# A change to a kernel

A Trainium2 kernel in raw Bass. Each change is traced through the code before it is run; then its result is given, and at the end why.

## The inputs

From the reference program:

~~~python
D_MODEL = 1024
BATCH = 1
SEQ = 512
DEPTH = 1
CHUNK = 64
Q_BLOCK = 128
N_BRANCH = 3
ATTN_HEADS = 8
ATTN_HEAD_DIM = 64
ATTN_WIDTH = ATTN_HEADS * ATTN_HEAD_DIM
POOL_WINDOWS = (2, 4, 8, 16)
POOL_GROUPS = 4
POOL_WIDTH = 512
POOL_GROUP_DIM = POOL_WIDTH // POOL_GROUPS
CONV_WIDTH = 512
CONV_K = 3
FFN_HIDDEN = -(-(8 * D_MODEL) // (3 * 256)) * 256
RMS_EPS = 1e-6
NEG_INF = -1e30
IN_SPLITS = (ATTN_WIDTH, ATTN_WIDTH, ATTN_WIDTH, ATTN_HEADS, POOL_WIDTH,
             CONV_WIDTH, CONV_WIDTH, CONV_WIDTH, N_BRANCH * D_MODEL)
IN_COLS = sum(IN_SPLITS)
IN_SPLIT_POINTS = tuple(int(p) for p in np.cumsum(IN_SPLITS)[:-1])
kernel_name = "hybrid_fox_pool_shortconv_gated_block"
_drawn_inputs = setup_inputs
def setup_inputs(seed: int = 0) -> dict:
    key = jax.random.key(seed)
    ks = jax.random.split(key, 18)
    f32 = jnp.float32
    def nrm(k, shape, fan_in):
        return jax.random.normal(k, shape, f32) * (fan_in ** -0.5)
    return {
        "x": jax.random.normal(ks[0], (BATCH, SEQ, D_MODEL), f32),
        "attn_norm": 1.0 + 0.05 * jax.random.normal(ks[1], (DEPTH, D_MODEL), f32),
        "w_in": nrm(ks[2], (DEPTH, D_MODEL, IN_COLS), D_MODEL),
        "b_forget": jax.random.uniform(ks[3], (DEPTH, ATTN_HEADS), f32, 1.0, 4.0),
        "b_gate": 0.1 * jax.random.normal(ks[4], (DEPTH, N_BRANCH * D_MODEL), f32),
        "w_proj_attn": nrm(ks[5], (DEPTH, ATTN_WIDTH, D_MODEL), ATTN_WIDTH),
        "pool_w": nrm(ks[6], (DEPTH, POOL_GROUPS, POOL_GROUP_DIM, POOL_GROUP_DIM), POOL_GROUP_DIM),
        "pool_scale": 1.0 + 0.1 * jax.random.normal(ks[7], (DEPTH, POOL_WIDTH), f32),
        "w_proj_pool": nrm(ks[8], (DEPTH, POOL_WIDTH, D_MODEL), POOL_WIDTH),
        "conv_w": nrm(ks[9], (DEPTH, CONV_K, CONV_WIDTH), CONV_K),
        "w_proj_conv": nrm(ks[10], (DEPTH, CONV_WIDTH, D_MODEL), CONV_WIDTH),
        "w_out": nrm(ks[11], (DEPTH, D_MODEL, D_MODEL), D_MODEL),
        "ffn_norm": 1.0 + 0.05 * jax.random.normal(ks[12], (DEPTH, D_MODEL), f32),
        "w_gate_up": nrm(ks[13], (DEPTH, D_MODEL, 2 * FFN_HIDDEN), D_MODEL),
        "w_down": nrm(ks[14], (DEPTH, FFN_HIDDEN, D_MODEL), FFN_HIDDEN),
        "final_norm": 1.0 + 0.05 * jax.random.normal(ks[15], (D_MODEL,), f32),
    }
def setup_inputs(seed=0):
    import zlib
    import numpy as np
    out = dict(_drawn_inputs(seed))
    spreads = {}
    factors = {}
    for name, (base, spread) in spreads.items():
        noise = np.random.default_rng([zlib.crc32(name.encode()), seed]).standard_normal(out[name].shape)
        drawn = base * np.exp(spread * noise) if base else spread * noise
        out[name] = __import__('jax').numpy.asarray(drawn.astype(out[name].dtype))
    for name, factor in factors.items():
        out[name] = (out[name] * factor).astype(out[name].dtype)
    return out
~~~

## The kernel

This version passes the check below. Parts that the changes do not touch are left out, as marked.

~~~python
from contextlib import ExitStack
import concourse.bass as bass
from concourse import mybir
ALU = mybir.AluOpType
ACT = mybir.ActivationFunctionType
F32 = mybir.dt.float32
F32R = mybir.dt.float32r
I32 = mybir.dt.int32
AX_X = mybir.AxisListType.X
P = 128
SLOTS = 3
UB = 8
EPS = 1e-6
NEG_INF = -1e30
STAGES = [("norm", 1, 0), ("front", 1, 9), ("pair", 4, 5), ("mix", 1, 6), ("rounds", 1, 90),
          ("out", 1, 8),
          ("ffn_first", 1, 2), ("ffn_head", 1, 6), ("turns", 1, 105),
          ("ffn_last", 1, 6), ("down", 1, 77)]
# ... lines 19 to 21 left out
LATER = ("out", "ffn_first", "ffn_head", "turns")
# ... lines 23 to 25 left out
LAST_STAGES = ("ffn_last", "down")
RAISED = {
    "free0": dict(front=1, pair=2, mix=1, out=2, ffn_first=1, ffn_head=1, ffn_last=1),
    "free1": dict(front=1, pair=2, mix=1, out=2, ffn_first=1, ffn_head=1, ffn_last=1),
    "free2": dict(front=1, pair=1, mix=1, out=2, ffn_head=1, ffn_last=1),
    "free3": dict(front=1, pair=5, mix=1, out=2, ffn_head=1, ffn_last=1),
    "free4": dict(front=2, pair=4, mix=2, out=2, ffn_head=1, ffn_last=1),
    "free5": dict(front=3, pair=4, mix=1, out=2, ffn_head=1, ffn_last=1),
    "free6": dict(front=2, pair=4, mix=1, out=2, ffn_first=1),
    "free7": dict(norm=1, front=2, pair=1, out=2),
    "full0": dict(norm=2, out=2, down=1), "full1": dict(norm=2, out=2),
    "full2": dict(norm=2, out=2, down=3),
    "full3": dict(norm=2, pair=5, out=1, down=1),
    "full4": dict(pair=4, out=2, down=2),
    "full5": dict(front=2, pair=4, out=2, down=1),
    "full6": dict(front=1, pair=4, out=2, ffn_first=1, down=2),
    "full7": dict(norm=1, front=1, pair=1, out=1),
# ... lines 43 to 52 stand in the diff
    first = 0
    for s, times, units in STAGES:
        if s == name:
            return first, units
        first += times * units
def count(what, stage, i, k):
    before = 0
    for s, times, _ in STAGES:
        if s == stage:
            return before + i * RAISED[what].get(s, 0) + k
        before += times * RAISED[what].get(s, 0)
# ... lines 64 to 74 left out
def hybrid_block(nc, x, attn_norm, w_in, b_forget, b_gate, w_proj_attn, pool_w, pool_scale,
# ... lines 76 to 78 left out
    S, D = x.shape
# ... lines 80 to 83 left out
    TB, DB, WB, FB = S // P, D // P, AW // P, FH // P
    POOL_WINDOWS = (2, 4, 8, 16)
    PAD = max(POOL_WINDOWS)
    SCALE = float(HD) ** -0.5
# ... lines 88 to 94 left out
    V_ATTN, V_FFN, V_GATE = 0, DB, 2 * DB
    V_SCALE = V_GATE + 3 * DB
    V_CONV = V_SCALE + WB
    N_VECS = V_CONV + conv_k * WB
    with ExitStack() as ctx:
        def sb(name, shape, dt=F32):
            return ctx.enter_context(nc.sbuf_tensor(name, shape, dt))
        def sem(name):
            return ctx.enter_context(nc.semaphore(name))
        operands = sb("operands", [P, (DB + FB) * 2 * S + S], F32R)
        big_y = sb("big_y", [P, DB * S])
# ... lines 106 to 108 left out
        big_x = sb("big_x", [P, DB * S])
# ... lines 110 to 130 left out
        x2_kept = nc.dram_tensor("x2_kept", [S, D], F32, kind="Internal").ap()
# ... lines 132 to 136 left out
        vecs = sb("vecs", [P, N_VECS])
# ... lines 138 to 141 left out
        stat = sb("stat", [P, 64])
# ... lines 143 to 151 left out
        H_HI, H_LO = opnd(0, DB)
# ... lines 153 to 168 left out
        PAIR, V_BANK = S // 2, 4
# ... lines 170 to 172 left out
        def half_rows(a):
            return slice(a * HD, (a + 1) * HD)
        def values(i, a, j):
            at = (2 * i + a) * S + j * P
            return sums_lo[:, at:at + P]
        def value_parts(t, low):
# ... lines 179 to 185 stand in the diff
        def value_rows(t):
            return banks[V_BANK + t][:].rearrange("p (i a c) -> p i a c", i=WB, c=HD)
        def pt_at(j):
            return PT_AT[j] + (P if j == TB - 1 else 0)
        def opd(at, index, n=S):
            return operands[:, bass.ds(at + index * S, n)]
# ... lines 192 to 203 left out
        def two(tile, step):
            return tile.rearrange("p (s c) -> p s c", c=TW)[:, 0:step + 1:step, :]
# ... lines 206 to 227 left out
        HALF = D // 2
# ... lines 229 to 248 left out
        TURNS_AT, TURN_SLOT = stage_of("turns")[0], stage_of("turns")[0] % SLOTS
# ... lines 250 to 273 left out
        def gate_bias(br, block):
            return vecs[:, V_GATE + br * DB + block:V_GATE + br * DB + block + 1]
# ... lines 276 to 281 left out
        F_LOW, F_COLS, F_ROWS = 32, 40, ((0, 0), (1, 0), (0, 2), (1, 2))
        vec_rows = work[0:N_VECS, PAD + 5 * S:PAD + 5 * S + P]
        pw_raw = big_y[:, 0:4 * P]
# ... lines 285 to 287 left out
        f_hi, f_lo = [big_y[r:r + H, F_AT:F_AT + S] for r in (0, F_LOW)]
        RSTD, DIAG = big_y[:, 0:S], big_y[:, S:2 * S]
# ... lines 290 to 294 left out
        NU = stage_of("down")[0]
        U_2, U_3, U_4 = NU + 2 * R, NU + 5 * R, NU + 6 * R
        AB, DB_, FB_, EB = (2, 3), (6, 7), (4, 5), (0, 1)
        SPARE, SPARE_AT = 2 * SLOTS, 2 * DB * S - D
# ... lines 299 to 304 left out
        SS_OUT, SS_DOWN, SS_LAST = 48, 56, 20
# ... lines 306 to 313 left out
        def tok(buf, t, c):
            return buf[:, t * D + c * HALF:t * D + (c + 1) * HALF]
        final_g = work[:, FG * S:FG * S + D]
        banks = [ctx.enter_context(nc.psum_tensor(f"bank{b}", [P, S], F32)) for b in range(8)]
        x_in = [sem(f"x_in{t}") for t in range(TB)]
# ... lines 319 to 330 left out
        full = [sem(f"full{b}") for b in range(8)]
        free = [sem(f"free{b}") for b in range(8)]
        op_hi, op_lo = sem("op_hi"), sem("op_lo")
        scalar_tile, vector_tile = sem("scalar_tile"), sem("vector_tile")
        row_max, exp_done, probs = sem("row_max"), sem("exp_done"), sem("probs")
        v_lo_part = sem("v_lo_part")
        vector_step = sem("vector_step")
        consts = sem("consts")
        pool_w_hi, pool_w_lo = sem("pool_w_hi"), sem("pool_w_lo")
        stored = sem("stored")
        x2_done, x2_square, x2_var = sem("x2_done"), sem("x2_square"), sem("x2_var")
        x2_rstd, out_left, out_right = sem("x2_rstd"), sem("out_left"), sem("out_right")
# ... lines 343 to 348 stand in the diff
        hid2_hi, hid2_lo = sem("hid2_hi"), sem("hid2_lo")
        hid3_hi, hid3_lo = sem("hid3_hi"), sem("hid3_lo")
        summed = sem("summed")
        added = sem("added")
        sums_done, sums_hi_done, sums_lo_done = sem("sums_done"), sem("sums_hi_done"), sem("sums_lo_done")
        weight_summed = sem("weight_summed")
        kept, posted, gates = sem("kept"), sem("posted"), sem("gates")
# ... lines 356 to 368 left out
        def wait_full(eng, b, stage, i, k):
            eng.wait_ge(full[b], count(f"full{b}", stage, i, k))
        def wait_unit(eng, stage, i, j):
            eng.wait_ge(used, unit(stage, i, j)[0] + 1)
        def wait_free(eng, b, stage, i, k):
            eng.wait_ge(free[b], count(f"free{b}", stage, i, k))
        block = ctx.enter_context(nc.Block())
        @block.sync
        def _(sp):
            def load(stage, i, j, halves, width=P):
# ... lines 379 to 384 left out
                elif stage == "ffn_last" and j < SLOTS:
                    v, part, sums = ((-2, F22, 3), (-1, F21, 4), (-1, F22, 4))[j]
                    v += len(TURNS)
                    sp.wait_ge(w_lo, turn_part(v, part) + 1)
                    sp.wait_ge(turn_summed, 4 * v + sums)
                    sp.sem_inc(loads_begun, 1)
                elif not (stage == "front" and n < SLOTS):
# ... lines 392 to 406 left out
            def load_x(t):
                sp.dma_start(big_x[:, t * D:(t + 1) * D], x[t * P:(t + 1) * P, :]
                             ).then_inc(x_in[t], 16)
            load_x(0)
            load_x(1)
            for src, at in ((attn_norm, V_ATTN), (ffn_norm, V_FFN), (b_gate, V_GATE),
# ... lines 413 to 427 left out
            wait_full(sp, 3, "norm", 0, 2)
# ... lines 429 to 554 left out
        def _(pool):
# ... lines 556 to 576 left out
            for n, (a, row) in enumerate(F_ROWS):
                r = (1 - a) * HD + row
                nc.gpsimd.tensor_tensor(stat[:, F_COLS + n:F_COLS + n + 1], ident[:, r:r + 1],
                                        ident[:, r + 1:r + 2], ALU.add).then_inc(f_consts, 1)
# ... lines 581 to 583 left out
            for t in range(TB):
                root(t, x1_var, x1_rstd)
            pool.wait_ge(f_rows, 4)
            pool.wait_ge(vector_tile, count("vector_tile", "front", 0, 2))
            for i in range(WB):
                if i > 0:
                    pool.wait_ge(full[6], count("full6", "pair", i - 1, 2))
                for a in range(2):
                    h, at = 2 * i + a, (1 - a) * HD
                    f_pair = big_y[h:h + F_LOW + 1:F_LOW, F_AT:F_AT + S]
# ... lines 594 to 604 left out
        def _(pe):
# ... lines 606 to 626 left out
            def whole(b, stage, i, j, k, hi, lo):
                s = unit_ready(stage, i, j)
                begin(b, stage, i, k)
                mm = product(b, s, [(c, c) for c in range(UB)], hi, lo, True, True)
                mm.then_inc(used, 1)
            pe.wait_ge(consts, 4)
# ... lines 633 to 639 stand in the diff
                tr = turn(t, k + 4)
                if t % 2:
                    tr.then_inc(full[k], 1)
            def value_block(k, tiles):
                j, n = k // 2, k % 2
                s = unit("front", 0, j)[1]
                w = slice(n * HALF, (n + 1) * HALF)
                for t in tiles:
# ... lines 648 to 651 left out
                    nc.tensor.matmul(to, op(H_HI + at, P), whi[:, s, w], start=k == 0, stop=False)
                    nc.tensor.matmul(to, op(H_HI + at, P), wlo[:, s, w], start=False, stop=False)
                    mm = nc.tensor.matmul(to, op(H_LO + at, P), whi[:, s, w], start=False,
# ... lines 655 to 659 left out
            def early_block(k):
# ... lines 661 to 665 left out
                for t in range(2):
                    if k == 0:
                        begin(V_BANK + t, "front", 0, 1)
                    nc.tensor.matmul(banks[V_BANK + t][:], op(H_HI + at[t], P), whi[:, s, w],
                                     start=k == 0, stop=False)
                pe.wait_ge(*((first_lo, 1) if k == 0 else (w_lo, n + 1)))
                for t in range(2):
                    nc.tensor.matmul(banks[V_BANK + t][:], op(H_HI + at[t], P), wlo[:, s, w],
                                     start=False, stop=False)
                pe.wait_ge(token_lo, k + 1)
                for t in range(2):
                    nc.tensor.matmul(banks[V_BANK + t][:], op(H_LO + at[t], P), whi[:, s, w],
                                     start=False, stop=False)
# ... lines 679 to 696 stand in the diff
                    turn_pair(t, k)
            value_block(5, (1,))
            for j in range(3):
                token_block(2 * j, 1)
                token_block(2 * j + 1, 1).then_inc(used, 1)
            unit_ready("front", 0, 3)
# ... lines 703 to 705 left out
            def pool_map(g):
# ... lines 707 to 715 left out
                nc.tensor.matmul(banks[b][:], op(PW_LO)[:, w], op(dh), start=False, stop=True
                                 ).then_inc(full[b], 1)
            def pool_in(g):
                b, use = POOL_IN[g]
                whole(b, "front", 0, VALUE_UNITS + g, use, H_HI, H_LO)
# ... lines 721 to 728 left out
            for k in range(DB):
                w = whi[:, s, k * P:(k + 1) * P]
                nc.tensor.matmul(banks[F_BANK][:], w, op(H_HI + k * S), start=(k == 0), stop=False)
                mm = nc.tensor.matmul(banks[F_BANK][:], w, op(H_LO + k * S), start=False,
# ... lines 733 to 736 left out
            for i in range(WB):
                whole(0, "pair", i, 0, 1, H_HI, H_LO)
                whole(1, "pair", i, 1, 1, H_HI, H_LO)
                s = unit_ready("pair", i, 2)
                begin(2, "pair", i, 1)
                product(2, s, [(c, c) for c in range(6)], H_HI, H_LO, True, False)
# ... lines 743 to 746 left out
                for a in range(2):
                    if a == 1:
                        product(2, s, [(6, 6)], H_HI, H_LO, False, False)
                    for b in range(TB):
# ... lines 751 to 755 left out
                        nc.tensor.matmul(dst, op(Q2[a] + b * P, P), op(K2[a], n),
                                         start=False, stop=True).then_inc(full[3 + b], 1)
                product(2, s, [(7, 7)], H_HI, H_LO, False, True
                        ).then_inc(used, 1)
                whole(0, "pair", i, 3, 2, H_HI, H_LO)
                def turn_probs(a):
                    pe.wait_ge(probs, count("probs", "pair", i, a + 1))
                    for j in range(TB):
                        begin(3 + j, "pair", i, 3 + a)
                        for b in range(j, TB):
                            at = a * L_COLS + L_AT[b] + j * P
                            tr = nc.tensor.transpose(banks[3 + j][:, b * P:(b + 1) * P],
                                                     big_y[:, at:at + P], ident[:])
                        tr.then_inc(full[3 + j], 1)
                s = unit_ready("pair", i, 4)
                begin(1, "pair", i, 2)
                product(1, s, [(c, c) for c in range(4)], H_HI, H_LO, True, False)
                turn_probs(0)
                product(1, s, [(c, c) for c in range(4, 6)], H_HI, H_LO, False, False)
                turn_probs(1)
                product(1, s, [(c, c) for c in range(6, 8)], H_HI, H_LO, False, True
                        ).then_inc(used, 1)
                for a, b, k in ((0, 7, 1), (1, 3, 5)):
# ... lines 779 to 789 left out
                    mm.then_inc(full[b], 1)
# ... lines 791 to 828 left out
            def project_part(r, j, m):
                br = ROUNDS[r][1]
                pe.wait_ge(w_lo, weight_part(r, j) + 1)
                if r == 0:
                    if m == 0:
                        pe.wait_ge(op_lo, count("op_lo", "pair", 3, 3))
                        wait_free(pe, YIELDS[0], "mix", 0, 1)
# ... lines 836 to 848 left out
            for r in range(len(ROUNDS)):
                a, b, d = TRIO[r % 2]
                if r == 0:
                    for x in (a, b, d):
                        wait_free(pe, x, "mix", 0, 1)
                elif r == 1:
                    wait_free(pe, a, "mix", 0, 2)
                    wait_free(pe, b, "mix", 0, 1)
                    wait_free(pe, d, "mix", 0, 1)
# ... lines 858 to 888 left out
            def turn_x1(c):
                for t in range(TB):
                    wait_free(pe, 4 * c + t, "out", 0, 1)
                for m in range(4 * c, 4 * c + 4):
                    for t in range(TB):
                        tr = nc.tensor.transpose(banks[m][:, t * P:(t + 1) * P],
                                                 big_x[:, t * D + m * P:t * D + (m + 1) * P],
                                                 ident[:])
                    tr.then_inc(full[m], 1)
            for j in range(8):
# ... lines 899 to 910 left out
                for t in range(TB):
# ... lines 912 to 917 left out
                    if n == 3 and t < TB - 1:
                        mm.then_inc(full[4 * c + t], 1)
# ... lines 920 to 938 left out
            pe.wait_ge(vector_tile, count("vector_tile", "ffn_first", 0, 1))
# ... lines 940 to 942 left out
            nc.tensor.matmul(banks[6][:], ones_r[:], diag_r[:, S:2 * S], start=False, stop=True
                             ).then_inc(full[6], 1)
# ... lines 945 to 985 left out
            for v in range(len(TURNS)):
                a, b, d = TRIO2[v % 2]
                if v == 0:
                    for x in (a, b):
                        wait_free(pe, x, "ffn_head", 0, 1)
                    wait_free(pe, d, "ffn_first", 0, 1)
                elif v == 1:
                    wait_free(pe, a, "out", 0, 2)
                    for x in (b, d):
                        wait_free(pe, x, "ffn_head", 0, 1)
# ... lines 996 to 1011 left out
            gate_up("ffn_last", 0, 0)
            pe.wait_ge(turn_gates, 2 * len(TURNS))
            pe.wait_ge(turn_posted, 4 * len(TURNS))
            for j in range(1, 3):
                gate_up("ffn_last", 0, j)
# ... lines 1017 to 1023 left out
            def both(pair, high, low, u, r, adds=None, onto=False, raises=1):
                pe.wait_ge(w_lo, u + 1)
                for m in range(2):
                    if r == 0 and not onto:
                        begin(pair[m], "down", 0, 1)
# ... lines 1029 to 1031 left out
                    if r == R - 1 and m == 0:
                        mm.then_inc(full[pair[m]], 1)
# ... lines 1034 to 1056 left out
            mm.then_inc(full[FB_[0]], 1)
# ... lines 1058 to 1060 left out
            mm.then_inc(full[FB_[1]], 1)
            pe.wait_ge(added, 14)
            for piece, b in zip(PIECES[TB - 1], LAST_BANKS):
# ... lines 1064 to 1066 left out
                mm.then_inc(full[b], 1)
        @block.scalar
        def _(act):
            def split_hi(stage, i, j):
# ... lines 1071 to 1074 left out
                elif stage == "ffn_last" and j < SLOTS:
                    act.wait_ge(used, turn_part(len(TURNS) - 1, (F1, F22, F4)[j]) + 1)
                elif not (stage == "front" and n < SLOTS):
                    act.wait_ge(used, n - SLOTS + 1)
                nc.scalar.copy(whi[:, s, :], raw[:, s, :]).then_inc(w_hi, 1)
            def operand_hi(dst, src, scale=1.0):
                nc.scalar.activation(dst, src, ACT.Copy, scale=scale).then_inc(op_hi, 1)
            def tile(dst, src, func, **kw):
                return nc.scalar.activation(dst, src, func, **kw).then_inc(scalar_tile, 1)
            nc.scalar.preload_act_table_set("natural_log_exp_and_others")
            def square(t):
                act.wait_ge(x_in[t], 16)
                tile(big_y[:, t * D:(t + 1) * D], big_x[:, t * D:(t + 1) * D], ACT.Square,
                     accum_out=stat[:, t:t + 1])
# ... lines 1089 to 1100 stand in the diff
            nc.scalar.copy(whi[:, 0, HALF:D], raw[:, 0, HALF:D]).then_inc(w_hi, 1)
            wait_free(act, 7, "norm", 0, 1)
            token_hi(0, 0)
            token_hi(1, 0)
            split_hi("front", 0, 1)
            for k in range(2, 6):
                token_hi(k, 0)
            split_hi("front", 0, 2)
            square(2)
            square(3)
# ... lines 1111 to 1116 left out
            def pool_out(g):
                b, _, filled = POOL_MAP[g]
                wait_full(act, b, "front", 0, filled)
                operand_hi(op(BR[1][0] + g * S), banks[b][:], vecs[:, V_SCALE + g:V_SCALE + g + 1])
            def diff_hi(g):
# ... lines 1122 to 1126 left out
                operand_hi(op(DF[g % 2][0]), diff)
            act.wait_ge(f_consts, 5)
            for n, at in enumerate(Q2 + K2):
                nc.scalar.activation(op(at), ones[:], ACT.Copy,
                                     scale=stat[:, F_COLS + n:F_COLS + n + 1]).then_inc(f_rows, 1)
# ... lines 1132 to 1136 left out
            for t in range(TB):
                nc.scalar.activation(value_parts(t, False), value_rows(t), ACT.Copy
# ... lines 1139 to 1156 left out
            tile(fe, banks[F_BANK][F_LOW:F_LOW + H, :], ACT.Copy)
            act.wait_ge(vector_tile, count("vector_tile", "front", 0, 1))
            tile(fe, fe, ACT.Exp, scale=-1.0)
# ... lines 1160 to 1164 left out
            for i in range(WB):
                wait_unit(act, "pair", i, 0)
                for a in range(2):
                    rows = half_rows(a)
                    nc.scalar.activation(op(QS[a], S, rows), banks[0][rows, :], ACT.Copy,
                                         scale=SCALE)
                    ins = nc.scalar.activation(op(Q2[a], S, rows), banks[0][rows, :], ACT.Copy,
                                               scale=SCALE)
# ... lines 1173 to 1175 left out
                for a in range(2):
                    ins = nc.scalar.activation(op(KK[a], S, half_rows(a)),
                                               banks[1][half_rows(a), :], ACT.Copy)
# ... lines 1179 to 1185 left out
                for a in range(2):
                    act.wait_ge(row_max, count("row_max", "pair", i, a + 1))
                    for b in range(TB):
                        lg = big_y[:, a * L_COLS + L_AT[b]:a * L_COLS + L_AT[b] + (b + 1) * P]
                        at = 4 * a + b
                        e = nc.scalar.activation(lg, lg, ACT.Exp, bias=stat[:, 16 + at:17 + at],
                                                 accum_out=stat[:, 24 + at:25 + at])
# ... lines 1193 to 1213 left out
                act.wait_ge(vector_tile, count("vector_tile", "pair", i, 1))
# ... lines 1215 to 1217 left out
            def gate(j, b, to, br, block):
                wait_unit(act, "mix", 0, j)
                nc.scalar.activation(wk(to), banks[b][:], ACT.Sigmoid, bias=gate_bias(br, block)
                                     ).then_inc(free[b], 1)
            def chunk_hi(c):
                act.wait_ge(sums_done, c + 1)
                for n in range(2):
                    nc.scalar.copy(sums_hi[:, (2 * c + n) * D:(2 * c + n + 1) * D],
                                   tail_32[:, n * D:(n + 1) * D]).then_inc(sums_hi_done, 1)
# ... lines 1227 to 1237 left out
            def sum_hi(r, j, c, done):
                act.wait_ge(weight_summed, 4 * r + done)
# ... lines 1240 to 1275 left out
            act.wait_ge(vector_tile, count("vector_tile", "pair", 3, 1))
# ... lines 1277 to 1324 left out
            def squares(stage, banks_of, junk, at, t, before):
# ... lines 1326 to 1328 left out
                tile(wk(junk), tok(big_x, t, c), ACT.Square,
                     accum_out=stat[:, at + t:at + t + 1])
# ... lines 1331 to 1369 left out
            for t in range(TB):
                ins = nc.scalar.activation(diag_r[:, S + t * P:S + (t + 1) * P], ident[:], ACT.Copy,
                                           scale=root_lo[:, t:t + 1])
# ... lines 1373 to 1375 left out
            wait_full(act, 6, "ffn_first", 0, 1)
# ... lines 1377 to 1381 left out
            wait_free(act, 0, "ffn_first", 0, 1)
            tile(wk(SG), wk(A1), ACT.Silu)
            split_hi("ffn_head", 0, 3)
            def high_again(kk):
# ... lines 1386 to 1388 left out
                else:
                    wait_unit(act, "ffn_head", 0, 1)
# ... lines 1391 to 1394 left out
            wait_free(act, 2, "ffn_head", 0, 1)
# ... lines 1396 to 1404 left out
            act.wait_ge(vector_step, count("vector_step", "ffn_head", 0, 1))
# ... lines 1406 to 1429 left out
            def right(at):
# ... lines 1431 to 1436 left out
            wait_free(act, 5, "ffn_head", 0, 1)
# ... lines 1438 to 1468 left out
            wait_free(act, 1, "ffn_head", 0, 1)
# ... lines 1470 to 1473 left out
            wait_free(act, 3, "ffn_last", 0, 1)
# ... lines 1475 to 1478 left out
            wait_free(act, 5, "ffn_last", 0, 1)
# ... lines 1480 to 1502 left out
            def left_square(t, adds):
                act.wait_ge(added, adds)
                act.wait_ge(scalar_tile, count("scalar_tile", "down", 0, t))
                tile(wk(JUNK), tok(big_x, t, 0), ACT.Square,
                     accum_out=stat[:, SS_DOWN + t:SS_DOWN + t + 1])
# ... lines 1508 to 1523 left out
            act.wait_ge(scalar_tile, count("scalar_tile", "down", 0, 4))
            def right_square(t):
# ... lines 1526 to 1529 left out
                nc.scalar.activation(wk(JUNK, hi - lo), tok(big_x, t, 1)[:, lo:hi], ACT.Square,
                                     accum_out=stat[:, SS_LAST + t:SS_LAST + t + 1]
                                     ).then_inc(x2_square, 1)
            def left_out(t):
                act.wait_ge(x2_rstd, t + 1)
                for lo, hi in PIECES[t]:
                    nc.scalar.activation(sent(t, 0)[:, lo:hi], tok(big_x, t, 0)[:, lo:hi],
                                         ACT.Copy, scale=stat[:, 12 + t:13 + t]
# ... lines 1538 to 1546 left out
            nc.scalar.activation(stat[:, SS_SUM:SS_SUM + 1],
                                 stat[:, SS_LAST + TB - 1:SS_LAST + TB], ACT.Identity,
                                 scale=1.0 / D, bias=stat[:, 15 + TB:16 + TB]).then_inc(last_part, 1)
# ... lines 1550 to 1553 left out
        def _(dve):
# ... lines 1555 to 1559 left out
            def leave():
                want = RAISED["vector_step"].get(where["stage"], 0)
                assert where["steps"] == want, (where, want)
            def step(ins):
                where["steps"] += 1
                ins.then_inc(vector_step, 1)
                dve.wait_ge(vector_step, count("vector_step", where["stage"], where["i"],
                                               where["steps"]))
# ... lines 1568 to 1572 left out
            def operand_lo(stage, i, k, hi, lo, src, scale=None, bank=None):
                dve.wait_ge(op_hi, count("op_hi", stage, i, k))
                if scale is None:
                    ins = nc.vector.tensor_tensor(lo, src, hi.bitcast(F32), ALU.subtract)
                else:
                    ins = nc.vector.scalar_tensor_tensor(out=lo, in0=src, scalar=scale,
# ... lines 1579 to 1581 left out
            enter("norm")
            dve.wait_ge(consts, 5)
            step(nc.vector.tensor_copy(recip16[:], steps16[:]))
            step(nc.vector.reciprocal(recip16[:], recip16[:]))
            for g, w in enumerate(POOL_WINDOWS):
                step(nc.vector.tensor_scalar(inv16[:, g, :], recip16[:], 1.0 / w, None, ALU.max))
            step(nc.vector.memset(cum[:, 0:PAD], 0.0))
            def mean_square(t):
                dve.wait_ge(scalar_tile, count("scalar_tile", "norm", 0, t + 1))
                nc.vector.tensor_scalar(stat[:, 4 + t:5 + t], stat[:, t:t + 1], 1.0 / D, EPS,
                                        ALU.mult, ALU.add).then_inc(x1_var, 1)
            def normed(t):
                dve.wait_ge(x1_rstd, t + 1)
                nc.vector.tensor_scalar(big_y[:, t * D:(t + 1) * D], big_x[:, t * D:(t + 1) * D],
                                        stat[:, 12 + t:13 + t], None, ALU.mult
# ... lines 1597 to 1603 stand in the diff
            def first_low(lo, hi, ready, done):
                dve.wait_ge(*ready)
# ... lines 1606 to 1626 stand in the diff
            first_low(HALF, D, (w_hi, unit("front", 0, 0)[0] + 1), w_lo)
            token_low(1, 0)
            split_lo("front", 0, 1)
            for k in range(2, 6):
                token_low(k, 0)
            split_lo("front", 0, 2)
            mean_square(2)
            normed(2)
            mean_square(3)
            token_low(6, 0)
            token_low(7, 0)
            normed(3)
# ... lines 1639 to 1649 left out
            def pool_diff(g):
# ... lines 1651 to 1654 left out
                step(nc.vector.tensor_tensor_scan(cum[:, PAD:], ones[:], banks[bank][:], 0.0,
                                                  ALU.mult, ALU.add))
                step(nc.vector.tensor_tensor(diff, cum[:, PAD:], cum[:, PAD - w:PAD + S - w],
                                             ALU.subtract))
                step(nc.vector.tensor_tensor(edge[:], diff[:, 0:PAD], inv16[:, g, :], ALU.mult))
                step(nc.vector.scalar_tensor_tensor(out=diff, in0=diff, scalar=1.0 / w,
# ... lines 1661 to 1666 left out
            def pool_lo(g, k):
                b = POOL_MAP[g][0]
                operand_lo("front", 0, k, op(BR[1][0] + g * S), op(BR[1][1] + g * S), banks[b][:],
                           vecs[:, V_SCALE + g:V_SCALE + g + 1], b)
# ... lines 1671 to 1692 left out
            nc.vector.scalar_tensor_tensor(out=fz, in0=banks[F_BANK][0:H, :], scalar=bias_f[:, 0:1],
                                           in1=fe, op0=ALU.add, op1=ALU.add
                                           ).then_inc(free[F_BANK], 1)
            wait_free(dve, F_BANK, "front", 0, F_USE)
            nc.vector.scalar_tensor_tensor(out=fe, in0=fz, scalar=-1.0, in1=fz, op0=ALU.mult,
                                           op1=ALU.max).then_inc(vector_tile, 1)
# ... lines 1699 to 1702 left out
            step(nc.vector.scalar_tensor_tensor(out=fz, in0=fz, scalar=0.0, in1=fe, op0=ALU.min,
                                                op1=ALU.subtract))
            step(nc.vector.tensor_tensor_scan(fe, ones[0:H, :], fz, 0.0, ALU.mult, ALU.add))
            step(nc.vector.tensor_copy(f_hi.bitcast(F32R), fe))
            nc.vector.tensor_tensor(f_lo.bitcast(F32R), fe, f_hi, ALU.subtract
                                    ).then_inc(vector_tile, 1)
            pool_lo(3, 8)
            dve.wait_ge(f_rows, 4)
            for a in range(2):
                for half in PT[a]:
                    zeros = op(half + PT_AT[TB - 1], P).bitcast(F32)
                    step(nc.vector.memset(zeros, 0.0))
            for i in range(WB):
                enter("pair", i)
                dve.wait_ge(op_hi, count("op_hi", "pair", i, 1))
                for a in range(2):
                    rows = half_rows(a)
                    ins = nc.vector.scalar_tensor_tensor(
# ... lines 1721 to 1725 left out
                for a in range(2):
                    rows = half_rows(a)
                    ins = nc.vector.tensor_tensor(op(K2[a], S, rows), banks[1][rows, :],
# ... lines 1729 to 1731 left out
                for a in range(2):
                    lg = big_y[:, a * L_COLS:(a + 1) * L_COLS]
                    for b in range(TB):
                        n = (b + 1) * P
                        wait_full(dve, 3 + b, "pair", i, a + 1)
                        nc.vector.tensor_tensor(lg[:, L_AT[b]:L_AT[b] + n], banks[3 + b][:, 0:n],
                                                mask[:, S - n:S], ALU.add).then_inc(free[3 + b], 1)
# ... lines 1739 to 1771 left out
                for a, b, k in ((0, 7, 1), (1, 3, 5)):
                    rows = half_rows(a)
                    dve.wait_ge(v_lo_part, count("v_lo_part", "pair", i, a + 1))
                    nc.vector.tensor_tensor(wk(PV, S, rows), banks[b][rows, :], wk(PV_LO, S, rows),
                                            ALU.add).then_inc(free[b], 1)
# ... lines 1777 to 1791 left out
                nc.vector.tensor_tensor(wk(CY), wk(CY), wk(CB), ALU.mult
                                        ).then_inc(vector_tile, 1)
# ... lines 1794 to 1796 left out
            def chunk_whole(c):
# ... lines 1798 to 1802 left out
                for n in range(2):
                    ins = nc.vector.tensor_tensor(
# ... lines 1805 to 1807 left out
            def chunk_sums(c):
                tile = tail_32[:, 0:2 * D].rearrange("p (k q c) -> p k q c", k=2, c=TOK)
                q = [tile[:, :, j, :] for j in range(4)]
                ins = nc.vector.tensor_tensor(q[3], q[3], q[1], ALU.subtract)
# ... lines 1812 to 1825 left out
            def sum_weights(r):
# ... lines 1827 to 1838 left out
                nc.vector.tensor_tensor(b12, b12, b22, ALU.add).then_inc(weight_summed, 1)
# ... lines 1840 to 1852 left out
            def first_merge(m, j, banks_of):
                wait_unit(dve, "mix", 0, j)
                for br, (b, k) in enumerate(banks_of):
                    wait_free(dve, (0, 1, 2, 5)[2 * m + br], "mix", 0, 1)
                    nc.vector.tensor_tensor(wk(ACC + m) if br == 0 else wk(2 * m + 1), banks[b][:],
                                            wk(2 * m + br), ALU.mult).then_inc(free[b], 1)
                for b, k in banks_of:
                    wait_free(dve, b, "mix", 0, k)
# ... lines 1861 to 2010 left out
            ins.then_inc(vector_tile, 1)
# ... lines 2012 to 2015 left out
            def first_sum(r):
# ... lines 2017 to 2019 left out
                nc.vector.tensor_tensor(chain(r), down_raw(r, 0), down_raw(r, 1),
                                        ALU.add).then_inc(summed, 1)
# ... lines 2022 to 2030 left out
            def gate_times_up(stage, k, slot):
                dve.wait_ge(scalar_tile, count("scalar_tile", stage, 0, k))
                wait_free(dve, 1 if stage == "ffn_first" else 3, stage, 0, 1)
# ... lines 2034 to 2079 left out
            wait_free(dve, 6, "ffn_first", 0, 1)
# ... lines 2081 to 2120 left out
            def turn_sums(v):
# ... lines 2122 to 2127 left out
                nc.vector.tensor_tensor(turn_sum(1), b11, b12, ALU.add).then_inc(turn_summed, 1)
                nc.vector.tensor_tensor(b12, b12, b22, ALU.add).then_inc(turn_summed, 1)
# ... lines 2130 to 2201 left out
            wait_free(dve, 1, "ffn_head", 0, 1)
# ... lines 2203 to 2225 left out
            def second_sums(r):
# ... lines 2227 to 2230 left out
                nc.vector.tensor_tensor(b12, b12, b22, ALU.add).then_inc(summed, 1)
                nc.vector.tensor_tensor(chain(r), chain(r), b22, ALU.add).then_inc(summed, 1)
# ... lines 2233 to 2252 left out
            def bank_done(b, k, u):
                if b in (AB[0], DB_[0], FB_[0], EB[0]):
                    wait_full(dve, b, "down", 0, k)
# ... lines 2256 to 2324 left out
            def x2_piece(t, piece):
# ... lines 2326 to 2329 left out
                else:
                    wait_full(dve, b, "down", 0, {0: 1, 2: 2}.get(t, 3 if piece == 0 else 1))
# ... lines 2332 to 2334 left out
                nc.vector.tensor_tensor(x2, banks[b][:, lo:hi], x2, ALU.add).then_inc(x2_done, 1)
            def left_gain(t):
                nc.vector.tensor_tensor(tok(big_x, t, 0), tok(big_x, t, 0), final_g[:, 0:HALF],
                                        ALU.mult).then_inc(vector_tile, 1)
# ... lines 2339 to 2356 left out
            dve.wait_ge(scalar_tile, count("scalar_tile", "down", 0, 4))
# ... lines 2358 to 2373 left out
            wait_full(dve, FB_[1], "down", 0, 1)
# ... lines 2375 to 2409 left out
~~~

## The check

Each version is built for the chip and then run in the instruction-level simulator with its race detector on. The run must end, and the outputs must be finite and agree with the reference within bounds. A version can fail by a data race, a semaphore race, a deadlock, NaN or inf, wrong values, a read of memory that it has not written, or a refusal by the build. The simulator fills memory that was never written with NaN and refuses most reads of bytes that still belong to an earlier tile. The race detector takes semaphore waits and drains, with what follows from them, as order. Queue order serves between TensorE's matmuls and transposes, except in the row-tile case below; on another engine it does not order a compute instruction's write after an earlier compute instruction's read, whatever the distance. It also counts as data races, when nothing orders them, two engines on one PSUM bank and 32-partition quadrant, reads included; two matmuls from different row tiles of one tiling mode into one bank and quadrant; and two Pool instructions in which different Q7 cores both read or both write the same 16 partitions, the cores being counted from each operand's start partition. A wait on an engine's compute instruction covers its earlier compute instructions. Most reads of SBUF or PSUM bytes last written under another tensor's name are refused, padding included.

## Change 1, to the kernel above

~~~diff
--- before.py
+++ after.py
@@ -43,10 +43,10 @@
     "op_hi": dict(norm=16, front=8, pair=14, rounds=8, out=8),
     "op_lo": dict(front=4, pair=3, rounds=8),
     "scalar_tile": dict(norm=4, front=3, out=8, ffn_first=1, ffn_head=1, down=4),
-    "vector_tile": dict(norm=4, front=2, pair=1, ffn_first=1, down=4),
+    "vector_tile": dict(norm=2, front=2, pair=1, ffn_first=1, down=4),
     "row_max": dict(pair=2), "exp_done": dict(pair=2), "probs": dict(pair=2),
     "v_lo_part": dict(pair=2),
-    "vector_step": dict(norm=9, front=23, pair=13, mix=6, ffn_first=3, ffn_head=5, turns=7, ffn_last=4,
+    "vector_step": dict(norm=11, front=23, pair=13, mix=6, ffn_first=3, ffn_head=5, turns=7, ffn_last=4,
                         down=3),
 }
 def stage_of(name):
@@ -179,7 +179,9 @@
             first, step = (2 * t + 1, 7) if low else (2 * t, 9)
             return sums_lo[:].rearrange("p (i x c) -> p i x c", i=WB, c=HD)[
                 :, :, first:first + step + 1:step, :]
-        def turned(k):
+        def turned(k, pair):
+            if pair == 0 and k in (4, 5):
+                return banks[k + 2][:, 0:PAIR]
             return banks[k % 4][:, k // 4 * PAIR:(k // 4 + 1) * PAIR]
         def pair_op(at, k, pair):
             return op(at + k * S + pair * PAIR, PAIR)
@@ -343,6 +345,8 @@
         power, last_left, last_part = sem("power"), sem("last_left"), sem("last_part")
         x1_var, x1_rstd, first_in = sem("x1_var"), sem("x1_rstd"), sem("first_in")
         first_hi, first_lo = sem("first_hi"), sem("first_lo")
+        left_normed, right_normed, right_turned = (sem("left_normed"), sem("right_normed"),
+                                                   sem("right_turned"))
         root_parts, diag_lo = sem("root_parts"), sem("diag_lo")
         norm_var, norm_rstd = sem("norm_var"), sem("norm_rstd")
         hid_sums, hid_hi, hid_lo = sem("hid_sums"), sem("hid_hi"), sem("hid_lo")
@@ -633,7 +637,7 @@
             for n in range(WARM):
                 nc.tensor.transpose(banks[7][:, VECS_AT:S], ident[:], ident[:])
             def turn(t, k):
-                return nc.tensor.transpose(turned(k)[:, t % 2 * P:(t % 2 + 1) * P],
+                return nc.tensor.transpose(turned(k, t // 2)[:, t % 2 * P:(t % 2 + 1) * P],
                                            big_y[:, t * D + k * P:t * D + (k + 1) * P], ident[:])
             def turn_pair(t, k):
                 turn(t, k)
@@ -679,18 +683,27 @@
             pe.wait_ge(const_in, 16 * 6)
             nc.tensor.transpose(banks[7][:, VECS_AT:VECS_AT + N_VECS], vec_rows,
                                 ident[0:N_VECS, 0:N_VECS]).then_inc(full[7], 1)
-            pe.wait_ge(vector_tile, 1)
-            for k in range(4):
-                turn_pair(0, k)
-            pe.wait_ge(vector_tile, 2)
-            for k in range(4):
-                turn_pair(1, k)
+            for t in range(2):
+                pe.wait_ge(left_normed, t + 1)
+                for k in range(4):
+                    tr = turn(t, k)
+                    if t == 1 and k < 2:
+                        tr.then_inc(full[k], 1)
+                pe.wait_ge(right_normed, t + 1)
+                for k in (6, 7, 4, 5):
+                    if t == 0 and k == 5:
+                        wait_free(pe, 7, "norm", 0, 1)
+                    tr = turn(t, k)
+                    if t == 1 and k > 5:
+                        tr.then_inc(full[k - 4], 1)
+                    elif t == 1:
+                        tr.then_inc(right_turned, 1)
             for k in range(5):
                 early_block(k)
             pe.wait_ge(token_lo, 6)
             value_block(5, (0,))
             for t in range(2, TB):
-                pe.wait_ge(vector_tile, t + 1)
+                pe.wait_ge(vector_tile, t - 1)
                 for k in range(4):
                     if t == 2:
                         pe.wait_ge(token_lo, k + 5)
@@ -1089,12 +1102,18 @@
             def token_hi(k, pair):
                 if k < 4:
                     wait_full(act, k, "norm", 0, pair + 1)
+                elif pair == 0 and k < 6:
+                    act.wait_ge(right_turned, k - 3)
                 else:
                     act.wait_ge(token_lo, DB * pair + k - 3)
-                operand_hi(pair_op(H_HI, k, pair), turned(k), vecs[:, V_ATTN + k:V_ATTN + k + 1])
-            square(0)
-            act.wait_ge(x_in[1], 16)
-            tile(big_y[:, D:D + HALF], big_x[:, D:D + HALF], ACT.Square, accum_out=stat[:, 1:2])
+                operand_hi(pair_op(H_HI, k, pair), turned(k, pair), vecs[:, V_ATTN + k:V_ATTN + k + 1])
+            for t in range(2):
+                act.wait_ge(x_in[t], 16)
+                tile(tok(big_y, t, 0), tok(big_x, t, 0), ACT.Square, accum_out=stat[:, t:t + 1])
+            act.wait_ge(x1_rstd, 1)
+            act.wait_ge(scalar_tile, count("scalar_tile", "norm", 0, 1))
+            nc.scalar.activation(tok(big_y, 0, 0), tok(big_x, 0, 0), ACT.Copy,
+                                 scale=stat[:, 12:13]).then_inc(left_normed, 1)
             act.wait_ge(first_in, 16)
             nc.scalar.copy(whi[:, 0, 0:HALF], raw[:, 0, 0:HALF]).then_inc(first_hi, 1)
             act.wait_ge(landed[0], 32)
@@ -1597,7 +1616,7 @@
                                         ).then_inc(vector_tile, 1)
             def token_low(k, pair):
                 dve.wait_ge(op_hi, DB * pair + k + 1)
-                nc.vector.scalar_tensor_tensor(out=pair_op(H_LO, k, pair), in0=turned(k),
+                nc.vector.scalar_tensor_tensor(out=pair_op(H_LO, k, pair), in0=turned(k, pair),
                                                scalar=vecs[:, V_ATTN + k:V_ATTN + k + 1],
                                                in1=pair_op(H_HI, k, pair).bitcast(F32),
                                                op0=ALU.mult, op1=ALU.subtract).then_inc(token_lo, 1)
@@ -1606,21 +1625,31 @@
                 nc.vector.tensor_tensor(wlo[:, 0, lo:hi], raw[:, 0, lo:hi],
                                         whi[:, 0, lo:hi].bitcast(F32), ALU.subtract
                                         ).then_inc(done, 1)
-            mean_square(0)
-            right, sum_right, part = tok(big_x, 1, 1), stat[:, 30:31], stat[:, 31:32]
-            dve.wait_ge(x_in[1], 16)
-            step(nc.vector.scalar_tensor_tensor(out=tok(big_y, 1, 1), in0=right, scalar=1.0,
-                                                in1=right, op0=ALU.mult, op1=ALU.mult,
-                                                accum_out=sum_right))
-            step(nc.vector.tensor_scalar(part, sum_right, 1.0 / D, EPS, ALU.mult, ALU.add))
-            dve.wait_ge(scalar_tile, count("scalar_tile", "norm", 0, 2))
-            nc.vector.scalar_tensor_tensor(out=stat[:, 5:6], in0=stat[:, 1:2], scalar=1.0 / D,
-                                           in1=part, op0=ALU.mult, op1=ALU.add).then_inc(x1_var, 1)
-            normed(0)
+            def half_squares(t):
+                right = tok(big_x, t, 1)
+                sum_right, part = stat[:, 30 + 2 * t:31 + 2 * t], stat[:, 31 + 2 * t:32 + 2 * t]
+                dve.wait_ge(x_in[t], 16)
+                step(nc.vector.scalar_tensor_tensor(out=tok(big_y, t, 1), in0=right, scalar=1.0,
+                                                    in1=right, op0=ALU.mult, op1=ALU.mult,
+                                                    accum_out=sum_right))
+                step(nc.vector.tensor_scalar(part, sum_right, 1.0 / D, EPS, ALU.mult, ALU.add))
+                dve.wait_ge(scalar_tile, count("scalar_tile", "norm", 0, t + 1))
+                nc.vector.scalar_tensor_tensor(out=stat[:, 4 + t:5 + t], in0=stat[:, t:t + 1],
+                                               scalar=1.0 / D, in1=part, op0=ALU.mult, op1=ALU.add
+                                               ).then_inc(x1_var, 1)
+            def half_normed(t, c, done):
+                dve.wait_ge(x1_rstd, t + 1)
+                nc.vector.tensor_scalar(tok(big_y, t, c), tok(big_x, t, c), stat[:, 12 + t:13 + t],
+                                        None, ALU.mult).then_inc(done, 1)
+            half_squares(0)
+            half_squares(1)
+            half_normed(0, 1, right_normed)
             wait_full(dve, 7, "norm", 0, 1)
             nc.vector.tensor_copy(vecs[:], banks[7][:, VECS_AT:VECS_AT + N_VECS]
                                   ).then_inc(free[7], 1)
-            normed(1)
+            dve.wait_ge(left_normed, 1)
+            half_normed(1, 0, left_normed)
+            half_normed(1, 1, right_normed)
             wait_free(dve, 7, "norm", 0, 1)
             first_low(0, HALF, (first_hi, 1), first_lo)
             token_low(0, 0)
~~~

### Trace

1. Hunks in order.
- RAISED: `vector_tile` norm 4→2, `vector_step` norm 9→11.
- `turned(k, pair)`: for pair 0, k=4 goes to bank 6 and k=5 to bank 7, columns 0:256.
- New semaphores `left_normed`, `right_normed`, `right_turned`.
- PE `turn` passes `t // 2` to `turned`.
- PE norm loop: tokens 0 and 1 are turned as left blocks, then right blocks in the order 6, 7, 4, 5, with a wait on `free[7]`. The later `vector_tile` wait becomes `t - 1`.
- ACT: `token_hi` waits `right_turned` for k=4 and 5. The squares of x tiles 0 and 1 cover the left half only. ACT normalises the left half of tile 0.
- DVE: `token_low` passes `pair`. `half_squares` and `half_normed` replace `mean_square(0)`, `normed(0)`, `normed(1)` and the single split square. Stat columns 30 to 33 are used.

2. Counters. The norm steps of DVE are copy 1, reciprocal 1, windows 4 and memset 1, making 7. `half_squares` has two `step` calls and runs twice, so the total is 11, matching RAISED and the assert in `leave`. `vector_tile` in norm is raised only by `normed(2)` and `normed(3)`, so 2. PE waits `t - 1` = 1 for t=2 and 2 for t=3, which match. `scalar_tile` in norm: left 0, left 1, `square(2)`, `square(3)` = 4, unchanged. `mean_square(2)` waits 3, which is `square(2)`. `x1_var` is raised for t = 0, 1, 2, 3 in that order, as the Pool `root` loop takes them.

3. Statistics of tiles 0 and 1. ACT waits `x_in[t]` and writes `tok(big_y, t, 0)` (columns 0:512 of the tile) and `stat[:, t]`. DVE waits `x_in[t]` and writes `tok(big_y, t, 1)`, a disjoint half. The accumulator is stat 30 (t=0) or 32 (t=1), and `part` is 31 or 33. The Trainium skill's Vector page warns that a same-engine read after write without a semaphore is stale; both of these writes pass through `step`, which waits on its own increment before the next instruction. `stat[:, t]` is read after `scalar_tile >= t+1`. Does anything else use 32 or 33 in this stage? The printed uses are 0–7, 12–31, `F_COLS` 40–43, and the SS columns 20, 48 and 56. In the printed lines the pair stage uses 16–31. The left-out lines could use 32–39 later, but DVE's reads of 32 and 33 end before `x1_var` reaches 2, on which `x1_rstd >= 2` and all that follows rests. Nothing printed collides.

4. Normalising tile 0, left. ACT waits `x1_rstd >= 1`, then `scalar_tile >= 1`, which is its own square over the same bytes, so the overwrite is ordered. It reads `stat[:, 12:13]`, which Pool's `root(0)` wrote. Per-partition `scale` with `ACT.Copy` is a form the kernel has elsewhere. Right half: DVE `half_normed(0, 1, right_normed)` overwrites the square junk after `step`.

5. Normalising tile 1. The left half was written as junk by ACT under `scalar_tile` 2; DVE waited for that in `half_squares(1)`. It then waits `left_normed >= 1` and raises it to 2. Is this a semaphore race, with two engines raising one semaphore? DVE's increment comes only after ACT's, so value 1 always means tile 0 and value 2 always means tile 1. PE's waits 1 and 2 are unambiguous. `right_normed` is DVE's alone, 1 then 2.

6. Deadlock question. ACT now waits on `x1_rstd` before `first_in` and the `whi` copies. The chain is ACT square 0 → DVE `x1_var` 1 → Pool root 0 → ACT; both squares are issued earlier on ACT, so nothing turns back. The Pool lines just before its root loop are left out; the printed ones wait on nothing from ACT. PE at t=0, k=5 waits `free[7]` = 1, raised by DVE's `vecs` copy, which waits for `full[7]` from the vector transpose, issued earlier on PE. DVE's copy stands after `half_normed(0, 1)` and before the wait on `left_normed`, so it needs nothing of PE's turns. DVE `half_normed(1, 1)` also needs nothing of PE's turns. No cycle.

7. Banks on PE, first pair. t=0: k=0..3 write banks 0..3 at columns 0:128; k=6 and 7 write banks 2 and 3 at 256:384; k=4 writes bank 6 at 0:128; k=5 writes bank 7 at 0:128. t=1 writes the next 128 columns. The vectors in bank 7 begin at `VECS_AT`; a 128-wide transpose fits `VECS_AT:S`, so it is 384, and 0:256 does not meet it. DVE's read of bank 7 would collide with PE's write even in disjoint columns, by the Trainium skill's PSUM page; `wait_free(pe, 7, "norm", 0, 1)` stands before the first k=5 write, and every later one follows on the same queue.

8. Release of each bank. At t=1, `full[0]` and `full[1]` rise after k=0 and k=1, with no further pair-0 write to those banks. `full[2]` and `full[3]` rise at k=6 and 7 (`k - 4` = 2, 3), after both halves of those banks. `right_turned` is 1 at k=4 and 2 at k=5; `token_hi` waits `k - 3` = 1 and 2. Each of the four `full` semaphores therefore gets one increment for this pair, and `turn_pair(3, k)` gives the second, so `wait_full(sp, 3, "norm", 0, 2)` still means that the last turn is done.

9. Readers. Could ACT and DVE share a bank? `token_low(k)` waits `op_hi >= k+1`, so it follows ACT on the same k. ACT on k=6 (bank 2) waits `token_lo >= 3`, i.e. DVE done with k=2; k=7 waits 4, i.e. bank 3 finished. ACT on k=4 no longer waits `token_lo >= 1`, but bank 6 has no other reader then, and bank 0 is no longer read for k=4. Bank 7 for k=5: DVE's `vecs` copy is finished, since PE waited `free[7]`. ACT reads `vecs` after its own `wait_free(act, 7, ...)`.

10. Second pair. At t=2, PE waits `token_lo >= k+5`: 5, 6, 7, 8. Bank 0 needs only k=0, bank 1 only k=1, bank 2 needs k=2 and 6 (7 covers), bank 3 needs k=3 and 7 (8 covers). `turned(k, 1)` keeps the old addresses. Banks 6 and 7 are read for k=4 and 5 before `token_lo` 6; what uses them next on PE? `early_block` and `value_block` with tiles 0 and 1 use `V_BANK + t`, banks 4 and 5. Other printed uses come after the turn loop, past `token_lo` 8, so no reader remains.

11. Old data and bits. Transposes leave has-written bits set in banks 6 and 7, but the printed accumulations begin with `start=k == 0` or a `True` start, which clears them. The transposes write all 256 columns that are read: t=0 gives 0:128, t=1 gives 128:256.

12. Remaining lines: `tok` is defined outside the engine blocks. Three more semaphores are a small growth; the left-out declarations prevent an exact total.

13. Weighing. The riskiest new access is the k=5 transpose into bank 7 beside DVE's copy of `vecs`; it is closed by `wait_free(pe, 7, "norm", 0, 1)`. The early reuse of banks 6 and 7 is closed by the `token_lo` waits up to 8. No fault is found in the printed lines; the residue is in left-out Pool lines and stat columns. The forecast is that the version passes.

Verdict before the run: it passes the check (chance of passing: 89 in 100).

### Result

The version passed the check. It also gave the right result on a Trainium2 chip.

## Why change 1 passed

A near version failed with a data race:

~~~text
PsumBankConflict: PSUM bank conflict (core 0): PE WRITE(bank7) and the earlier DVE READ(bank7) both use PSUM bank 7, partitions 0-31, and nothing orders them: the earlier instruction is DVE instruction #15 and engine PE is only synchronized with DVE instructions through #14.
Prior Instruction I-7761 : DVE TensorCopy wait:S[full7]>=1 out=[dt.float32@vecs_set:[[56, 128], [1, 56]]] in=[dt.float32@bank7_set+384:[[512, 128], [1, 56]]]  update:S[free7]++1
[cut]
~~~

From that version to this one:

~~~diff
--- before.py
+++ after.py
@@ -692,4 +692,6 @@
                 pe.wait_ge(right_normed, t + 1)
                 for k in (6, 7, 4, 5):
+                    if t == 0 and k == 5:
+                        wait_free(pe, 7, "norm", 0, 1)
                     tr = turn(t, k)
                     if t == 1 and k > 5:
~~~

The place where this could most easily have broken is bank 7. `turned` now sends k=5 of the first pair to columns 0:256 of bank 7, while DVE copies the vectors out of columns from `VECS_AT` (384, 56 wide) of that bank. The columns are disjoint, but by the check's rule, and by the Trainium skill's PSUM page, two engines on one bank and 32-partition quadrant conflict whatever the columns.

What keeps it right is `wait_free(pe, 7, "norm", 0, 1)` before the t=0, k=5 turn. Only DVE's `tensor_copy` into `vecs` raises `free[7]` in this stage, so the wait means that the read has ended. The t=1 turn follows on PE's queue.

The near version lacks exactly these two lines, and its message names the pair: a PE write to bank 7 and the DVE TensorCopy reading `bank7_set+384`. DVE's printed order gives 7 steps, 3 instructions for each of two `half_squares` calls, `half_normed(0, 1, right_normed)` as the 14th and the copy as the 15th. That fits "only synchronized with DVE instructions through #14": `right_normed >= 1` covers the 14th, and the copy is next. The wait makes no cycle, because, in the printed lines, the only thing of PE's that the copy and the DVE instructions before it need is `full[7]`, which PE raises earlier.

The trace in hindsight. The forecast was right. Step 7 decided it: it named the collision in disjoint columns of bank 7 and the wait that closes it, and step 6 showed that this wait cannot deadlock. Step 6 left open the unprinted Pool lines before `root`, step 3 the stat columns of unprinted lines, and step 12 the total number of semaphores. The pass settles that none of these fails the check, and the correct run on a Trainium2 chip agrees for the version that passed. No chip run of the near version is shown.

To carry over. When a matmul or transpose output moves into a PSUM bank that another engine still reads, check that a wait or drain before the first write covers that read, such as a wait on the read's own increment or on that of a later compute instruction of its engine; disjoint columns give no protection, and a wait on the reader's preceding instruction does not cover it.
